# A change to a kernel

A Trainium2 kernel in raw Bass. Each change is traced through the code before it is run; then its result is given, and at the end why.

## The inputs

From the reference program:

~~~python
D_MODEL = 1024
BATCH = 1
SEQ = 256
DEPTH = 2
CHUNK = 64
N_META = 16
Q_BLOCK = 128
EPS = 1e-5
N_A_LAYERS = DEPTH // 2
N_B_LAYERS = DEPTH - N_A_LAYERS
DIFF_HEAD_DIM = 64
DIFF_HEADS = D_MODEL // (2 * DIFF_HEAD_DIM)
DIFF_V_DIM = 2 * DIFF_HEAD_DIM
ROPE_THETA = 500000.0
ROT_DIM = DIFF_HEAD_DIM // 4
MLA_HEADS = D_MODEL // 64
MLA_NOPE = 64
MLA_ROPE = 32
MLA_V = 64
Q_LORA = 3 * D_MODEL // 8
KV_LORA = D_MODEL // 4
MLA_ROPE_THETA = 10000.0
D_FF = 128 * ((8 * D_MODEL // 3 + 127) // 128)
CONV_W = 3
HEAD_DIM = 64
N_HEADS_A = D_MODEL // (2 * HEAD_DIM)
N_HEADS_B = D_MODEL // (2 * HEAD_DIM)
N_KV_B = N_HEADS_B // 4
N_HEADS_C = D_MODEL // HEAD_DIM
WINDOW_B = 128
DILATION_PAIRS = ((128, 1), (512, 4), (2048, 16))
BLOCK = 128
D_FF_2 = 4 * D_MODEL
EPS_2 = 1e-6
EVEN_IN_WIDTH = 3 * N_HEADS_A * HEAD_DIM + N_HEADS_B * HEAD_DIM + 2 * N_KV_B * HEAD_DIM
EVEN_MIX_WIDTH = (N_HEADS_A + N_HEADS_B) * HEAD_DIM
ODD_MIX_WIDTH = N_HEADS_C * HEAD_DIM
def setup_inputs(seed=0):
    out = dict(first_inputs(seed))
    for name, value in second_inputs(seed + 1).items():
        if name != "x":
            out[name + "_2"] = value
    return out
def setup_inputs(seed=0):
    import zlib
    import numpy as np
    out = dict(_drawn_inputs(seed))
    spreads = {}
    factors = {'a_sub_norm': 2.834,
     'kv_norm': 8.0,
     'kv_a_norm': 8.0,
     'b_attn_norm': 8.0,
     'b_q_a_norm': 8.0,
     'ffn_norm': 2.823,
     'ffn_conv_b': 8.0,
     'g_mix_2': 4.286,
     'a_q_gain_2': 8.0,
     'a_k_gain_2': 8.0,
     'b_q_gain_2': 8.0,
     'b_k_gain_2': 8.0,
     'c_q_gain_2': 8.0,
     'c_k_gain_2': 8.0,
     'b_sinks_2': 24.304}
    for name, (base, spread) in spreads.items():
        noise = np.random.default_rng([zlib.crc32(name.encode()), seed]).standard_normal(out[name].shape)
        drawn = base * np.exp(spread * noise) if base else spread * noise
        out[name] = __import__('jax').numpy.asarray(drawn.astype(out[name].dtype))
    for name, factor in factors.items():
        out[name] = (out[name] * factor).astype(out[name].dtype)
    return out
~~~

## The kernel

This version passes the check below. Parts that the changes do not touch are left out, as marked.

~~~python
from contextlib import ExitStack
import numpy as np
import concourse.bass as bass
from concourse import mybir
F32 = mybir.dt.float32
F32R = mybir.dt.float32r
ALU = mybir.AluOpType
ACT = mybir.ActivationFunctionType
AX = mybir.AxisListType
ds = bass.ds
P = 128
D = 1024
META = 16
SEQ = 256
T = META + SEQ
KC = D // P
# ... lines 17 to 19 left out
RAW = 4
SPL = 2
SLOT = 2048
BANK = 512
EPS1, EPS2 = 1e-5, 1e-6
HEAD = 6
LAM_INIT = 0.8 - 0.6
NEG = -1e30
BIG = 3e38
LAG = {"A": 2, "B": 1, "E": 1, "O": 1}
def columns(*parts):
    at, where = 0, {}
    for name, n in parts:
        where[name] = at
        at += n
    return where, at
VEC, NVEC = columns(("a_attn", 8), ("kv", 8), ("b_attn", 8), ("ffn0", 8), ("ffn1", 8), ("final", 8),
# ... lines 37 to 39 left out
CST, NCST = columns(("ident", P), ("upper", P), ("heads", P), ("cosA", T), ("sinA", T), ("cosQ", T),
                    ("sinQ", T), ("cosK", T), ("sinK", T), ("mask1", 416), ("mask2", 384))
LINEARS = (
    ("a_qk",      8, 1, 16,  8, 128,  256,    0, T,   "rope",  "A"),
    ("a_v",       4, 1,  8,  8, 128,  256,    0, T,   "copy",  "A"),
    ("a_o",       4, 1,  8,  8, 128,  256,    0, T,   "res",   "D"),
    ("in0",      22, 1, 44,  8, 128,  256,    0, T,   "gated", "AG"),
    ("out0",     16, 2,  8, 11, 128,  128,    0, T,   "res",   "D"),
    ("dkv",       1, 1,  2,  8, 128,  256,    0, T,   "copy",  "A"),
    ("dkr",       1, 1,  1,  8,  32,   32,    0, T,   "rope",  "A"),
    ("dq",        2, 1,  3,  8, 128,  256,    0, T,   "copy",  "A"),
    ("ukv",       2, 1, 16,  2, 128, 1024,    0, T,   "kv",    "AD"),
    ("uq",        4, 1, 16,  3,  96,  384,    0, T,   "rope",  "A"),
    ("b_o",       4, 1,  8,  8, 128,  256,   14, T - 14, "res", "D"),
    ("in1",      22, 1, 44,  8, 128,  256,   14, T - 14, "gated", "AG"),
    ("out1",     16, 2,  8, 11, 128,  128, META, SEQ, "res",   "D"),
    ("e_qk",      7, 1, 13,  8, 128,  256, META, SEQ, "plain", "D"),
    ("e_v",       3, 1,  5,  8, 128,  256, META, SEQ, "copy",  "A"),
# ... lines 58 to 69 left out
def stages():
    made, sizes, turn, freed = {}, [], 0, {"A": 0, "D": 0, "G": HEAD}
    before = None
    for name, n, spg, blocks, kcs, mw, row, first, tokens, kind, by in LINEARS:
        st = Part()
        st.name, st.slots, st.spg, st.blocks, st.kcs, st.mw = name, n, spg, blocks, kcs, mw
        st.first, st.n, st.kind, st.by = first, tokens, kind, by
        st.slot0, st.turn, st.before = len(sizes), turn, before
        st.per = row // mw
        st.width = [min(st.per, blocks - j * st.per) * mw if spg == 1 else mw for j in range(n)]
        sizes += [kcs * w for w in st.width]
        st.step = 2 if spg == 2 else 1
        st.turns = blocks * st.step
        turn += st.turns
        st.freed = {}
# ... lines 85 to 87 left out
        st.freed_end = {e: freed[e] for e in by}
        st.per_body = 4 if spg == 2 else 4 * st.per
        st.banks = 8 if kind == "gated" else 4
        st.loops = (n - 2) // 4 if (n - 2) // 4 >= 2 else 0
        made[name] = before = st
    return made, sizes
def ge(eng, sem, i, a, c):
    if isinstance(i, int):
        if i * a + c > 0:
            eng.wait_ge(sem, i * a + c)
# ... lines 98 to 104 stand in the diff
        def sem(name):
            return ctx.enter_context(nc.semaphore(name))
# ... lines 107 to 118 left out
        cst = sb("cst", NCST)
        vec = sb("vec", NVEC)
        ones = sb("ones", P)
# ... lines 122 to 143 left out
        oB2 = overlay("B2_", ("xb_hi", KC * T, F32R), ("xb_lo", KC * T, F32R), ("k", 16 * T, F32),
                      ("q", 16 * T, F32), ("V", 3 * D, F32), ("c", 5 * T, F32), ("c_hi", 5 * T, F32R),
                      ("c_lo", 5 * T, F32R))
        oG = overlay("G_", ("g_hi", 32 * SEQ, F32R), ("g_lo", 32 * SEQ, F32R), ("relu", 2 * SEQ, F32),
                     ("gate", 2 * SEQ, F32))
        oE = overlay("E_", ("qk", 13 * SEQ, F32), ("k2", 10 * SEQ, F32), ("vT", 5 * SEQ, F32), ("V", 2 * 640, F32),
                     ("O", 2 * D, F32), *SOFT, ("bias", 4 * 384, F32), ("nsq", 2 * SEQ, F32),
# ... lines 151 to 157 stand in the diff
        def bank(b, lo=0, n=BANK, parts=slice(0, P)):
            return ps[parts, b * BANK + lo:b * BANK + lo + n]
        def c_(name, lo=0, n=None, parts=slice(0, P)):
            at = CST[name] + lo
            return cst[parts, at:at + n]
# ... lines 163 to 169 stand in the diff
        head_sq = sem("head_sq")
        scored = sem("scored")
        turned = sem("turned")
        mixed = sem("mixed")
# ... lines 174 to 179 stand in the diff
        silued = sem("silued")
        g_rounded = sem("g_rounded")
        lned = sem("lned")
        rstd_made = sem("rstd_made")
        x_rounded = sem("x_rounded")
        exped = sem("exped")
# ... lines 186 to 191 stand in the diff
        lo_made = sem("lo_made")
# ... lines 193 to 197 left out
        gated = sem("gated")
        g_rest = sem("g_rest")
        scaled = sem("scaled")
        x_rest = sem("x_rest")
# ... lines 202 to 206 left out
        dve_meta = sem("dve_meta")
# ... lines 208 to 210 left out
        cosed = sem("cosed")
        squared = sem("squared")
        ssq = sem("ssq")
        k_rope = sem("k_rope")
        bias_made = sem("bias_made")
        set_up = sem("set_up")
        k2_zeroed = sem("k2_zeroed")
        freed = {"A": freedA, "D": freedD, "G": gated}
        count = {s.name: HEAD for s in (silued, conved, gated, g_rest)}
# ... lines 220 to 223 left out
        def norm(gain, e, dim, src, chunks, first, n, dst=None, extra_ssq=True):
            p = Part()
            p.gain, p.eps, p.dim, p.src, p.chunks = gain, e, dim, src, chunks
            p.first, p.n, p.dst, p.rstd = first, n, dst, None
            if extra_ssq:
                p.ssq, p.squared, p.summed = take(ssq, chunks), take(squared, chunks - 1), take(summed, 1)
                p.lned, p.rstd = take(lned, 1), take(rstd_made, 1)
            p.scaled = take(scaled, chunks)
            if dst != "h":
                p.rounded, p.rest = take(x_rounded, chunks), take(x_rest, chunks)
            return p
# ... lines 235 to 266 left out
        N = {}
# ... lines 268 to 274 left out
        N["ffn0"] = norm("ffn0", 0, D, "h", KC, 0, T)
        for name, l in (("in0", 0), ("in1", 1)):
            st = ST[name]
            st.layer = l
            st.conved, st.gated = take(conved, 3 * NF1), take(gated, NF1)
            st.silued = take(silued, NF1)
        N["kv"] = norm("kv", 0, D, "h", KC, 0, T)
        N["b_attn"] = norm("b_attn", 0, D, "h", KC, 0, T, dst="xb", extra_ssq=False)
        N["kv_a"] = norm("kv_a", 0, 256, "ckv", 2, 0, T, dst="ckv")
        N["q_a"] = norm("q_a", 0, 384, "cq", 3, 0, T, dst="cq")
        atB = attention(oB, "B", 16, 1, 64, 96 ** -0.5, True, 8, D)
        xB = split_x(KC)
        N["ffn1"] = norm("ffn1", 0, D, "h", KC, 14, T - 14)
        N["final"] = norm("final", 0, D, "h", KC, META, SEQ, dst="h")
        N["mix0"] = norm("mix0", 1, D, "h", KC, META, SEQ)
        atE = attention(oE, "E", 16, 1, 64, 64 ** -0.5, False, 5, 640)
# ... lines 291 to 310 left out
        FG_D, FG_A, FG_P = take(dve_meta, 5), take(act_meta, 2), take(pe_meta, 2)
        for a, st, n, e in ((atE, ST["e_qk"], 13, 1), (atO, ST["f_qk"], 16, 1)):
# ... lines 313 to 321 left out
        def from_x(ready):
            return (lambda k, n: xpair(k, n)), x_rest, ready
        def from_cols(hi_t, lo_t, stride, s, ready, chunk0=0):
            return (lambda k, n: (hi_t[:, (chunk0 + k) * stride:(chunk0 + k) * stride + n],
                                  lo_t[:, (chunk0 + k) * stride:(chunk0 + k) * stride + n])), s, ready
        src = {
            "a_qk": from_x(N["a_attn"].rest), "a_v": from_x(N["a_attn"].rest), "a_o": from_x(xA.rest),
            "in0": from_x(N["ffn0"].rest), "in1": from_x(N["ffn1"].rest),
            "out0": from_cols(oF["g_hi"], oF["g_lo"], T, g_rest, ST["in0"].g_rest),
            "out1": from_cols(oF["g_hi"], oF["g_lo"], T, g_rest, ST["in1"].g_rest),
            "dkv": from_x(N["kv"].rest), "dkr": from_x(N["kv"].rest),
            "dq": from_cols(oB2["xb_hi"], oB2["xb_lo"], T, x_rest, N["b_attn"].rest),
            "ukv": from_cols(oB2["c_hi"], oB2["c_lo"], T, x_rest, N["kv_a"].rest),
            "uq": from_cols(oB2["c_hi"], oB2["c_lo"], T, x_rest, N["q_a"].rest, 2),
            "b_o": from_x(xB.rest),
            "e_qk": from_x(N["mix0"].rest), "e_v": from_x(N["mix0"].rest), "e_o": from_x(xE.rest),
            "up0": from_x(N["mlp0"].rest), "up1": from_x(N["mlp1"].rest),
            "down0": from_cols(oG["g_hi"], oG["g_lo"], SEQ, g_rest, ST["up0"].g_rest),
# ... lines 340 to 415 left out
        def _(sp):
# ... lines 417 to 435 left out
            for k in range(KC):
                sp.wait_ge(freedD, last.freed["D"] + 2 * (k + 1))
                sp.dma_start(out[k], hcol(k, META, SEQ)).then_inc(stored, 16)
            sp.wait_ge(stored, 16 * KC)
        @block.tensor
        def _(pe):
# ... lines 442 to 448 left out
            def slot(st, i, j, first):
# ... lines 450 to 461 left out
                for c, b in order:
                    turn = (k0 + b) * st.step
                    if b not in waited:
# ... lines 465 to 472 stand in the diff
                    kc = jj * st.kcs + c
# ... lines 474 to 483 left out
                    mm = passes(target, s, slice(w0, w0 + st.mw), xs, kc == 0, kc == st.spg * st.kcs - 1)
                    if c == st.kcs - 1:
                        mm.then_inc(done, 1)
            def linear(st):
                if st.before:
                    for e in st.before.by:
                        pe.wait_ge(freed[e], st.before.freed_end[e])
                if st.kind == "forget":
                    return forget_gate(st)
                if st.loops:
                    for j in range(4):
                        slot(st, 0, j, True)
                    with pe.Fori(1, st.loops) as i:
                        for j in range(4):
                            slot(st, i, j, False)
                    done_slots = 4 * st.loops
                else:
                    done_slots = 0
                for j in range(done_slots, st.slots):
# ... lines 503 to 508 stand in the diff
                    if u >= 2:
                        pe.wait_ge(n_ln, q.at + u - 1)
                    pe.matmul(bank(5 + u % 2, 0, SEQ), c_("heads", 0, P), q.o["nsq"][:, (u % 2) * SEQ:(u % 2 + 1) * SEQ],
                              start=True, stop=True).then_inc(head_sq, 1)
            def norm_sum(n):
                pe.wait_ge(ssq, n.ssq + n.chunks)
                pe.matmul(bank(4, 0, n.n), ones[:, :], acc[:, 0:n.n], start=True, stop=True).then_inc(summed, 1)
            def forget_gate(st):
                pe.wait_ge(lo_made, 2 * (st.slot0 + 1))
                at = (st.slot0 % SPL) * SLOT
                for c in range(KC):
                    pe.wait_ge(x_rest, N["mix1"].rest + c + 1)
                for t in range(2):
                    for c in range(KC):
                        hi_x, lo_x = (x[:, t * P:t * P + P] for x in xpair(c, SEQ))
                        hi_w, lo_w = (w[:, at + c * 16:at + c * 16 + 16] for w in (w_hi, w_lo))
                        to = bank(7, 16 * t, 16)
                        pe.matmul(to, hi_x, hi_w, start=c == 0, stop=False)
                        pe.matmul(to, lo_x, hi_w, start=False, stop=False)
                        mm = pe.matmul(to, hi_x, lo_w, start=False, stop=c == KC - 1)
                mm.then_inc(done, 1)
            def forget_sums():
                lf = oO["lf"]
                pe.wait_ge(dve_meta, FG_D + 3)
                pe.matmul(bank(4, 0, 16), c_("upper", 0, P), lf[:, 0:16], start=True, stop=True)
                pe.matmul(bank(4, 16, 16), ones[:, :], lf[:, 0:16], start=True, stop=False)
                pe.matmul(bank(4, 16, 16), c_("upper", 0, P), lf[:, 16:32], start=False, stop=True).then_inc(pe_meta, 1)
                to = slice(0, 16)
# ... lines 537 to 542 stand in the diff
                if a.meta and unit == v_by(a, a.meta_at[0]):
                    pe.wait_ge(dve_meta, a.md + 2)
# ... lines 545 to 554 left out
            def scores(a, u):
                for m in range(a.maps):
                    if u >= 2:
                        pe.wait_ge(maxed, a.maxed + 2 * (a.maps * (u - 2) + m + 1))
# ... lines 559 to 570 stand in the diff
                    pe.wait_ge(combined, a.combined + u + 1)
                else:
# ... lines 573 to 577 left out
                for t in range(2):
                    col, nk = s_cols(a, u, 0, t)
# ... lines 580 to 587 left out
            def mix(a, u):
# ... lines 589 to 595 left out
                for t in range(2):
# ... lines 597 to 602 left out
                    for x, (l, r) in enumerate(parts):
                        mm = pe.matmul(bank(6, t * a.dv, a.dv), l, r, start=x == 0, stop=x == len(parts) - 1)
                mm.then_inc(mixed, 1)
            def meta_queries(a, u):
                if u in a.meta_at:
                    pe.wait_ge(v_out, a.v_out + v_by(a, u))
                if u == a.meta_at[0]:
                    for m in range(a.maps):
                        for v in range(a.heads):
                            q, k = qk_of(a, v, m, 0, META)
                            mm = pe.matmul(bank(7, (m * a.heads + v) * META, META, slice(0, META)), q, k, start=True, stop=True)
# ... lines 614 to 669 left out
            pe.wait_ge(consts_in, 48)
# ... lines 671 to 674 left out
            for e in ST["a_v"].by:
                pe.wait_ge(freed[e], ST["a_v"].freed_end[e])
            pe.wait_ge(roped, ST["a_qk"].rope + 16)
            attend(atA, xA)
            linear(ST["a_o"])
            norm_sum(N["ffn0"])
            linear(ST["in0"])
            linear(ST["out0"])
            norm_sum(N["kv"])
            linear(ST["dkv"])
            linear(ST["dkr"])
            linear(ST["dq"])
            norm_sum(N["kv_a"])
            linear(ST["ukv"])
            norm_sum(N["q_a"])
            linear(ST["uq"])
            for e in ST["uq"].by:
                pe.wait_ge(freed[e], ST["uq"].freed_end[e])
            pe.wait_ge(roped, ST["uq"].rope + 16)
            pe.wait_ge(k_rope, 2)
            attend(atB, xB)
            linear(ST["b_o"])
            norm_sum(N["ffn1"])
# ... lines 698 to 703 left out
            pe.wait_ge(freedA, ST["e_v"].freed_end["A"])
# ... lines 705 to 713 left out
            forget_sums()
# ... lines 715 to 722 stand in the diff
            linear(ST["up1"])
            linear(ST["down1"])
        @block.scalar
        def _(act):
            def split(s0, i, half, st=None, turns=0):
# ... lines 728 to 733 left out
                to, fr = (s0 % SPL) * SLOT, (s0 % RAW) * SLOT
                act.activation(w_hi[:, to + a:to + b], raw[:, fr + a:fr + b], ACT.Copy).then_inc(hi_made, 1)
# ... lines 736 to 739 left out
            def slot(st, i, j):
# ... lines 741 to 744 left out
                else:
                    for k in ks:
                        if st.kind in ("rope", "copy"):
                            b = k % 4
                            ge(act, done, i, pb, st.turn + k + 1)
                            if st.kind == "rope":
                                ge(act, roped, i, pb, st.rope + k - 1)
                                to = rope_buf(st, "tmp", k, st.mw)
                            else:
                                to = blk(st.name, i, pb, k, st.n)
# ... lines 755 to 774 left out
                if st.kind == "relu2":
                    for k in ks:
                        ge(act, gated, i, pb, st.gated + k + 1)
                        act.activation(oG["g_hi"][:, ds(i * (pb * SEQ) + k * SEQ, SEQ)], oG["gate"][:, (k % 2) * SEQ:(k % 2 + 1) * SEQ],
                                       ACT.Copy).then_inc(g_rounded, 1)
            def gated_a(st, i, j):
# ... lines 781 to 784 left out
                act.activation(oF["abuf"][:, at:at + st.n], bank(2 * j % st.banks, 0, st.n), ACT.Copy).then_inc(freedA, 1)
# ... lines 786 to 791 left out
            def gated_hi(st, i, j):
                n = T if st.layer == 0 else SEQ
                ge(act, gated, i, 4, st.gated + j + 1)
                act.activation(oF["g_hi"][:, ds(i * (4 * T) + j * T, n)], oF["gate"][:, (j % 2) * T:(j % 2) * T + n],
                               ACT.Copy).then_inc(g_rounded, 1)
            def linear(st):
                if st.loops:
                    with act.Fori(0, st.loops) as i:
                        for j in range(4):
                            slot(st, i, j)
                for j in range(4 * st.loops, st.slots):
                    slot(st, 0, j)
# ... lines 804 to 809 stand in the diff
                    act.wait_ge(freedD, q.ready + u + 1)
# ... lines 811 to 813 left out
            def head_rstd(q, units):
                for u in units:
# ... lines 816 to 819 left out
                    act.activation(q.o["nln"][:, b:b + SEQ], bank(5 + u % 2, 0, SEQ), ACT.Ln, scale=1.0 / 64,
                                   bias=eps[:, 1:2]).then_inc(n_ln, 1)
                for u in units:
# ... lines 823 to 826 left out
                    act.activation(q.o["nrs"][:, b:b + SEQ], q.o["nln"][:, b:b + SEQ], ACT.Exp, scale=-0.5).then_inc(n_rs, 1)
            def norm_rstd(n):
                act.wait_ge(summed, n.summed + 1)
                act.activation(ln_v[:, 0:n.n], bank(4, 0, n.n), ACT.Ln, scale=1.0 / n.dim,
                               bias=eps[:, n.eps:n.eps + 1]).then_inc(lned, 1)
                act.wait_ge(lned, n.lned + 1)
                act.activation(rstd[:, 0:n.n], ln_v[:, 0:n.n], ACT.Exp, scale=-0.5).then_inc(rstd_made, 1)
            def norm_hi(n):
                for c in range(n.chunks):
                    act.wait_ge(scaled, n.scaled + c + 1)
                    act.activation(norm_dst(n, c)[0], xn[:, (c % 2) * T:(c % 2) * T + n.n], ACT.Copy).then_inc(x_rounded, 1)
            def probs(a, u):
                for m in range(a.maps):
                    for t in range(2):
                        col, nk = s_cols(a, u, m, t)
                        k = stat_col(a, u, m, t)
                        act.wait_ge(maxed, a.maxed + k + 1)
                        view = a.o["S"][:, col:col + nk]
# ... lines 845 to 851 left out
            def v_store(a, unit):
                act.wait_ge(v_turned, a.v_turned + unit + 1)
                to = a.o["V"][:, 0:2 * a.vwidth].rearrange("p (t c) -> p t c", t=2)[:, :, unit * P:unit * P + P]
# ... lines 855 to 918 left out
            act.wait_ge(consts_in, 48)
# ... lines 920 to 927 left out
            norm_rstd(N["ffn0"])
            norm_hi(N["ffn0"])
            act.preload_act_table(ACT.Silu)
            linear(ST["in0"])
            act.preload_act_table_set("natural_log_exp_and_others")
            linear(ST["out0"])
            norm_rstd(N["kv"])
            norm_hi(N["kv"])
            norm_hi(N["b_attn"])
            linear(ST["dkv"])
            linear(ST["dkr"])
            linear(ST["dq"])
            norm_rstd(N["kv_a"])
            norm_hi(N["kv_a"])
            linear(ST["ukv"])
            norm_rstd(N["q_a"])
            norm_hi(N["q_a"])
            linear(ST["uq"])
            attend(atB, xB)
            linear(ST["b_o"])
            norm_rstd(N["ffn1"])
            norm_hi(N["ffn1"])
# ... lines 950 to 967 left out
            act.wait_ge(dve_meta, FG_D + 1)
            act.activation(oO["ez"][:, :], oO["az"][:, :], ACT.Exp, scale=-1.0).then_inc(act_meta, 1)
            act.wait_ge(dve_meta, FG_D + 2)
            act.activation(oO["az"][:, :], oO["ez"][:, :], ACT.Ln).then_inc(act_meta, 1)
# ... lines 972 to 980 left out
        def _(dve):
            def split(s0, i, half):
# ... lines 983 to 985 left out
                to, fr = (s0 % SPL) * SLOT, (s0 % RAW) * SLOT
# ... lines 987 to 1011 left out
                        dve.tensor_tensor(oG["gate"][:, (k % 2) * SEQ:(k % 2 + 1) * SEQ], bank(b, 0, SEQ),
                                          oG["relu"][:, (k % 2) * SEQ:(k % 2 + 1) * SEQ], ALU.mult).then_inc(gated, 1)
# ... lines 1014 to 1057 left out
                dve.tensor_tensor(oF["gate"][:, at:at + n], bank((2 * j + 1) % st.banks, 0, n), oF["silu"][:, at:at + n],
                                  ALU.mult).then_inc(gated, 1)
# ... lines 1060 to 1063 left out
            def linear(st):
                if st.kind == "gated" and st.layer == 0:
                    for b in range(2):
                        dve.memset(oF["abuf"][:, b * (T + 2):b * (T + 2) + 2], 0.0).then_inc(dve_meta, 1)
                    dve.wait_ge(dve_meta, st.zeroed + 2)
                if st.loops:
                    with dve.Fori(0, st.loops) as i:
                        for j in range(4):
                            slot(st, i, j)
                for j in range(4 * st.loops, st.slots):
                    slot(st, 0, j)
                    if st.name in ("e_qk", "e_v", "f_qk", "f_v"):
                        head_scale(*qkn_units(st, j, 2))
# ... lines 1077 to 1089 left out
            def norm_scale(n):
                if n.rstd is not None:
                    dve.wait_ge(rstd_made, n.rstd + 1)
                def scale(c):
                    if n.dst != "h":
                        ge(dve, x_rest, 0, 0, n.rest + max(0, c - 1))
                    to = hcol(c, n.first, n.n) if n.dst == "h" else xn[:, (c % 2) * T:(c % 2) * T + n.n]
                    dve.scalar_tensor_tensor(to, norm_src(n, c), v_(n.gain, c), rstd[:, 0:n.n],
                                             ALU.mult, ALU.mult).then_inc(scaled, 1)
                def rest(c):
                    hi, lo = norm_dst(n, c)
                    dve.wait_ge(x_rounded, n.rounded + c + 1)
                    dve.tensor_tensor(lo, xn[:, (c % 2) * T:(c % 2) * T + n.n], hi.bitcast(F32),
                                      ALU.subtract).then_inc(x_rest, 1)
                scale(0)
                for c in range(1, n.chunks):
                    scale(c)
                    if n.dst != "h":
                        rest(c - 1)
                if n.dst != "h":
                    rest(n.chunks - 1)
# ... lines 1111 to 1243 left out
            dve.wait_ge(consts_in, 48)
            for q in range(2):
                at = VEC["lam"] + 128 * q
                dve.tensor_tensor_reduce(lam_t[:, 0:64], vec[:, at:at + 64], vec[:, at + 64:at + 128], 1.0, 0.0,
                                         ALU.mult, ALU.add, lam[:, q:q + 1]).then_inc(dve_meta, 1)
# ... lines 1249 to 1253 left out
            dve.tensor_scalar(lam[:, 5:6], lam[:, 4:5], -LAM_INIT, None, ALU.add).then_inc(dve_meta, 1)
# ... lines 1255 to 1263 left out
            linear(ST["a_o"])
            norm_scale(N["ffn0"])
            linear(ST["in0"])
            linear(ST["out0"])
            norm_scale(N["kv"])
            norm_scale(N["b_attn"])
            linear(ST["dkv"])
            linear(ST["dkr"])
            linear(ST["dq"])
            norm_scale(N["kv_a"])
            linear(ST["ukv"])
            norm_scale(N["q_a"])
            linear(ST["uq"])
            attend(atB, xB)
            linear(ST["b_o"])
            norm_scale(N["ffn1"])
            linear(ST["in1"])
            linear(ST["out1"])
            norm_scale(N["final"])
# ... lines 1283 to 1292 left out
            dve.wait_ge(done, ST["fg"].turn + 1)
            z3 = oO["z"][:, :].rearrange("p (t c) -> p t c", t=2)
            dve.tensor_tensor(z3, bank(7, 0, 32).rearrange("p (t c) -> p t c", t=2),
                              vec[:, VEC["forget"]:VEC["forget"] + 16].unsqueeze(1).broadcast_to([P, 2, 16]),
                              ALU.add).then_inc(freedD, 1)
            dve.wait_ge(freedD, ST["fg"].freed["D"] + 1)
            dve.scalar_tensor_tensor(oO["az"][:, :], oO["z"][:, :], -1.0, oO["z"][:, :], ALU.mult, ALU.max).then_inc(dve_meta, 1)
            dve.wait_ge(act_meta, FG_A + 1)
            dve.tensor_scalar(oO["ez"][:, :], oO["ez"][:, :], 1.0, None, ALU.add).then_inc(dve_meta, 1)
            dve.wait_ge(act_meta, FG_A + 2)
            dve.scalar_tensor_tensor(oO["lf"][:, :], oO["z"][:, :], 0.0, oO["az"][:, :], ALU.min, ALU.subtract).then_inc(dve_meta, 1)
            linear(ST["f_qk"])
            dve.wait_ge(pe_meta, FG_P + 1)
            dve.tensor_scalar(oO["c8"][:, :], bank(4, 0, 32), 8.0, None, ALU.mult).then_inc(dve_meta, 1)
            dve.wait_ge(pe_meta, FG_P + 2)
            dve.tensor_scalar(oO["cT"][0:16, :], bank(7, 0, SEQ, slice(0, 16)), -8.0, None, ALU.mult).then_inc(dve_meta, 1)
# ... lines 1309 to 1315 left out
        def _(pool):
            def squares(n, ready, at, step=1):
                if n.summed:
                    pool.wait_ge(summed, n.summed)
                for c in range(n.chunks):
                    pool.wait_ge(ready, at + (c + 1) * step)
                    view = norm_src(n, c)
                    if c == 0:
                        pool.tensor_tensor(acc[:, 0:n.n], view, view, ALU.mult).then_inc(ssq, 1)
                        continue
                    pool.wait_ge(ssq, n.ssq + c)
                    pool.tensor_tensor(sq[:, 0:n.n], view, view, ALU.mult).then_inc(squared, 1)
                    pool.wait_ge(squared, n.squared + c)
                    pool.tensor_tensor(acc[:, 0:n.n], acc[:, 0:n.n], sq[:, 0:n.n], ALU.add).then_inc(ssq, 1)
            def cosines(st):
                def one(i, k):
                    ge(pool, freedA, i, 8, st.freed["A"] + k + 1)
                    ge(pool, roped, i, 8, st.rope + k - 1)
                    pool.tensor_tensor(rope_buf(st, "rot", k, st.mw), rope_buf(st, "tmp", k, st.mw),
                                       c_("cos" + TAB[st.name], 0, T, slice(0, st.mw)), ALU.mult).then_inc(cosed, 1)
                for k in range(st.blocks):
                    one(0, k)
            def residual_squares(n, st):
                squares(n, freedD, st.freed["D"], st.step)
# ... lines 1340 to 1342 left out
            pool.memset(eps[:, 1:2], EPS2).then_inc(set_up, 1)
            squares(N["a_attn"], consts_in, 48, 0)
            cosines(ST["a_qk"])
            residual_squares(N["ffn0"], ST["a_o"])
            residual_squares(N["kv"], ST["out0"])
            pool.wait_ge(freedA, ST["dkv"].freed["A"])
            squares(N["kv_a"], freedA, ST["dkv"].freed["A"])
            cosines(ST["dkr"])
            squares(N["q_a"], freedA, ST["dq"].freed["A"])
            pool.wait_ge(roped, ST["dkr"].rope + 1)
            pool.wait_ge(done, ST["ukv"].turn)
            pool.wait_ge(ssq, N["q_a"].ssq + 3)
            pool.tensor_copy(oB["k"][64:96, 0:8 * T].rearrange("p (h t) -> p h t", t=T),
                             kr[0:32, :].unsqueeze(1).broadcast_to([32, 8, T])).then_inc(k_rope, 1)
            pool.tensor_copy(oB["k"][64:96, 8 * T:16 * T].rearrange("p (h t) -> p h t", t=T),
                             kr[0:32, :].unsqueeze(1).broadcast_to([32, 8, T])).then_inc(k_rope, 1)
            pool.wait_ge(k_rope, 2)
            cosines(ST["uq"])
            residual_squares(N["ffn1"], ST["b_o"])
            residual_squares(N["final"], ST["out1"])
            squares(N["mix0"], scaled, N["final"].scaled)
            for u in range(16):
                if u == 0:
                    pool.wait_ge(done, ST["e_qk"].turn)
# ... lines 1367 to 1369 left out
                pool.dma_start(oE["bias"][:, (u % 4) * 384:(u % 4) * 384 + 384], even_bias[u]).then_inc(bias_ring[u % 4], 16)
            residual_squares(N["mlp0"], ST["e_o"])
# ... lines 1372 to 1386 stand in the diff
    packed = np.zeros((len(SIZES), P, SLOT), np.float32)
    for st in ST.values():
# ... lines 1389 to 1401 left out
def constants():
    cst = np.zeros((P, NCST), np.float32)
    def put(name, a, row=0):
        cst[row:row + a.shape[0], CST[name]:CST[name] + a.shape[1]] = a
    put("ident", np.eye(P))
    put("upper", np.triu(np.ones((P, P))))
    put("heads", np.kron(np.eye(2), np.ones((64, 64))))
    cos, sin = rope_rows(500000.0, 8)
    for name in ("cosA", "cosQ", "cosK"):
        put(name, np.ones((P, T)))
    for row in (0, 64):
        put("cosA", cos, row), put("sinA", sin, row)
    cos, sin = rope_rows(10000.0, 16)
    put("cosQ", cos, 64), put("sinQ", sin, 64)
    put("cosK", cos), put("sinK", sin)
    pos = np.arange(T)
    chunk = np.where(pos < META, 0, 1 + (pos - META) // 64)
    see = chunk[None, :] <= chunk[:, None]
    put("mask1", np.where(np.concatenate([see[META:META + P, :META + P], see[META + P:]], axis=1), 0, NEG))
    t = np.arange(SEQ)
    dist = t[:, None] - t[None, :]
    both = lambda m: np.concatenate([m[:P, :P], m[P:]], axis=1)
    put("mask2", both(np.where(dist >= 0, 0, NEG)))
    slopes = 2.0 ** (-8.0 * np.arange(1, 17) / 16)
    times = sum(((dist % d == 0) & (dist <= w)).astype(int) for w, d in ((128, 1), (512, 4), (2048, 16)))
    times = np.where(dist >= 0, times, 0)
    bias = np.zeros((16, P, 384), np.float32)
    for u in range(16):
        if u < 8:
            b = np.where(times > 0, -slopes[8 + u] * dist + np.log(np.maximum(times, 1)), NEG)
# ... lines 1432 to 1439 stand in the diff
        vec[:, VEC[name] + at:VEC[name] + at + a.shape[1]] = a
    col = lambda v: v.reshape(-1, P).T
    for name, v in (("a_attn", i["a_attn_norm"]), ("kv", i["kv_norm"]), ("b_attn", i["b_attn_norm"]),
# ... lines 1443 to 1457 left out
def kernel(**inputs):
# ... lines 1459 to 1464 left out
    w = {
# ... lines 1466 to 1473 left out
        "fg": odd[:, 3072:], "f_qk": odd[:, :2048], "f_v": odd[:, 2048:3072], "f_o": i["w_out_odd_2"][0],
        "up1": i["w_up_2"][1], "down1": i["w_down_2"][1],
# ... lines 1476 to 1484 stand in the diff
    program(nc, *args, out)
    r = _run(nc, [{"in_" + k: a for k, a in arrays.items()}], core_ids=[0])
    y = r.results[0]["out"].reshape(KC, P, SEQ).transpose(2, 0, 1).reshape(1, SEQ, D)
    return np.ascontiguousarray(y)
~~~

## The check

Each version is built for the chip and then run in the instruction-level simulator with its race detector on. The run must end, and the outputs must be finite and agree with the reference within bounds. A version can fail by a data race, a semaphore race, a deadlock, NaN or inf, wrong values, a read of memory that it has not written, or a refusal by the build. The simulator fills memory that was never written with NaN and refuses most reads of bytes that still belong to an earlier tile.

## Change 1, to the kernel above

~~~diff
--- before.py
+++ after.py
@@ -98,7 +98,7 @@
     else:
         assert c > 0, c
         eng.wait_ge(sem, i * a + c)
-def program(nc, tokens, weights, vecs, consts, even_bias, onehot, out):
+def program(nc, tokens, weights, vecs, consts, even_bias, out):
     ST, SIZES = stages()
     NSLOTS = len(SIZES)
     with ExitStack() as ctx:
@@ -151,7 +151,7 @@
                      ("nln", 2 * SEQ, F32), ("nrs", 2 * SEQ, F32), ("es", 32, F32))
         oO = overlay("O_", ("qk", 16 * SEQ, F32), ("k2", 16 * SEQ, F32), ("vT", 8 * SEQ, F32), ("V", 2 * D, F32),
                      ("O", 2 * D, F32), *SOFT, ("bias", 4 * 384, F32), ("nsq", 2 * SEQ, F32),
-                     ("nln", 2 * SEQ, F32), ("nrs", 2 * SEQ, F32), ("onehot", 16 * P, F32),
+                     ("nln", 2 * SEQ, F32), ("nrs", 2 * SEQ, F32), ("cs", 16 * SEQ, F32),
                      ("cT", SEQ, F32), ("z", 32, F32), ("az", 32, F32), ("ez", 32, F32),
                      ("lf", 32, F32), ("c8", 32, F32))
         ps = ctx.enter_context(nc.psum_tensor("ps", [P, 8 * BANK], F32))
@@ -163,7 +163,7 @@
         def v_(name, k=0, parts=slice(0, P)):
             return vec[parts, VEC[name] + k:VEC[name] + k + 1]
         landed = [sem(f"landed{i}") for i in range(RAW)]
-        consts_in, bias_in, onehot_in, stored = (sem(n) for n in ("consts_in", "bias_in", "onehot_in", "stored"))
+        consts_in, stored = sem("consts_in"), sem("stored")
         bias_ring = [sem(f"bias_ring{i}") for i in range(4)]
         done = sem("done")
         summed = sem("summed")
@@ -174,6 +174,7 @@
         v_turned = sem("v_turned")
         o_turned = sem("o_turned")
         pe_meta = sem("pe_meta")
+        spread = sem("spread")
         row_turn = sem("row_turn")
         hi_made = sem("hi_made")
         freedA = sem("freedA")
@@ -186,6 +187,7 @@
         o_out = sem("o_out")
         v_out = sem("v_out")
         act_meta = sem("act_meta")
+        spread_out = sem("spread_out")
         n_sq = sem("n_sq")
         n_ln = sem("n_ln")
         n_rs = sem("n_rs")
@@ -465,8 +467,10 @@
                         waited.add(b)
                         if not (first and turn < st.banks):
                             if st.kind == "gated":
-                                ge(pe, freedA, i, 4, st.freed["A"] + j - 3)
-                                ge(pe, gated, i, 4, st.freed["G"] + j - 3)
+                                if b == 0:
+                                    ge(pe, freedA, i, 4, st.freed["A"] + j - 3)
+                                else:
+                                    ge(pe, gated, i, 4, st.freed["G"] + j - 3)
                             else:
                                 for e in st.by:
                                     ge(pe, freed[e], i, 4 * (1 if st.spg == 2 else st.per), st.freed[e] + turn - 3)
@@ -503,6 +507,8 @@
                     slot(st, 0, j, done_slots == 0)
                     if st.name in ("e_qk", "e_v", "f_qk", "f_v"):
                         head_sums(*qkn_units(st, j, 1))
+                    if st.name == "f_v":
+                        spread_sums(j)
             def head_sums(q, units):
                 for u in units:
                     pe.wait_ge(n_sq, q.at + u + 1)
@@ -537,6 +543,17 @@
                 pe.matmul(bank(7, 0, P, to), lf[:, 0:16], c_("upper", 0, P), start=True, stop=True)
                 pe.matmul(bank(7, P, P, to), lf[:, 0:16], ones[:, :], start=True, stop=False)
                 pe.matmul(bank(7, P, P, to), lf[:, 16:32], c_("upper", 0, P), start=False, stop=True).then_inc(pe_meta, 1)
+            def spread_sums(j):
+                if j == 0:
+                    pe.wait_ge(dve_meta, FG_D + 5)
+                for u in range(4 * j, 4 * j + 4):
+                    if u >= 4 and u % 2 == 0:
+                        pe.wait_ge(spread_out, u // 2 - 1)
+                    mm = pe.matmul(bank((4, 7)[u // 2 % 2], u % 2 * SEQ, SEQ),
+                                   cst[0:16, CST["ident"] + u:CST["ident"] + u + 1].broadcast_to([16, P]),
+                                   oO["cT"][0:16, :], start=True, stop=True)
+                    if u % 2:
+                        mm.then_inc(spread, 1)
             def turn_v(a, unit):
                 if unit >= 1:
                     pe.wait_ge(v_out, a.v_out + unit)
@@ -559,12 +576,7 @@
                     for t, (q0, nk, col) in enumerate(a.tiles):
                         q, _ = qk_of(a, u, m, q0, P)
                         _, k = qk_of(a, u, m, a.off, nk)
-                        to = bank(m * 2 + u % 2, col, nk)
-                        gate = a.name == "O"
-                        mm = pe.matmul(to, q, k, start=True, stop=not gate)
-                        if gate:
-                            mm = pe.matmul(to, oO["onehot"][0:16, u * P:u * P + P], oO["cT"][0:16, 0:nk],
-                                           start=False, stop=True)
+                        mm = pe.matmul(bank(m * 2 + u % 2, col, nk), q, k, start=True, stop=True)
                     mm.then_inc(scored, 1)
             def turn_p(a, u):
                 if a.maps == 2:
@@ -715,8 +727,7 @@
             linear(ST["f_v"])
             pe.wait_ge(freedA, ST["f_v"].freed_end["A"])
             pe.wait_ge(qk_done, atO.qkn.at + 16)
-            pe.wait_ge(dve_meta, FG_D + 5)
-            pe.wait_ge(onehot_in, 16)
+            pe.wait_ge(spread_out, 8)
             attend(atO, xO)
             linear(ST["f_o"])
             norm_sum(N["mlp1"])
@@ -804,6 +815,11 @@
                     if st.name in ("e_qk", "e_v", "f_qk", "f_v"):
                         head_squares(*qkn_units(st, j, 0))
                         head_rstd(*qkn_units(st, j, 1))
+                    if st.name == "f_v":
+                        for v in (2 * j, 2 * j + 1):
+                            act.wait_ge(spread, v + 1)
+                            act.activation(oO["cs"][:, v * 2 * SEQ:(v + 1) * 2 * SEQ], bank((4, 7)[v % 2]), ACT.Copy)\
+                               .then_inc(spread_out, 1)
             def head_squares(q, units):
                 for u in units:
                     b = (u % 2) * SEQ
@@ -1372,15 +1388,15 @@
             residual_squares(N["mix1"], ST["down0"])
             pool.wait_ge(done, ST["fg"].turn)
             pool.memset(oO["k2"][:, :], 0.0).then_inc(k2_zeroed, 1)
-            pool.dma_start(oO["onehot"][0:16, :], onehot).then_inc(onehot_in, 16)
             pool.wait_ge(dve_meta, FG_D + 4)
             for u in range(16):
+                pool.wait_ge(spread_out, u // 2 + 1)
                 if u >= 4:
                     pool.wait_ge(maxed, atO.maxed + 2 * (u - 3))
                 for t, (_, nk, col) in enumerate(atO.tiles):
                     view = oO["bias"][:, (u % 4) * 384 + col:(u % 4) * 384 + col + nk]
-                    pool.tensor_scalar(view, c_("mask2", col, nk), oO["c8"][:, 16 * t + u:16 * t + u + 1], None,
-                                       ALU.add).then_inc(bias_made, 2)
+                    pool.scalar_tensor_tensor(view, oO["cs"][:, u * SEQ:u * SEQ + nk], oO["c8"][:, 16 * t + u:16 * t + u + 1],
+                                              c_("mask2", col, nk), ALU.add, ALU.add).then_inc(bias_made, 2)
             residual_squares(N["mlp1"], ST["f_o"])
 def pack_weights(w):
     ST, SIZES = stages()
@@ -1432,8 +1448,7 @@
         else:
             b = np.where((dist >= 0) & (dist < 128), -slopes[u - 8] * dist, NEG)
         bias[u] = both(np.where(b > NEG, 8 * b, NEG))
-    onehot = np.kron(np.eye(16), np.ones((1, P))).astype(np.float32)
-    return cst, bias, onehot
+    return cst, bias
 def pack_vectors(i):
     vec = np.zeros((P, NVEC), np.float32)
     def put(name, a, at=0):
@@ -1476,9 +1491,9 @@
     }
     tokens = np.concatenate([i["meta_tokens"], i["x"][0]], axis=0)
     tokens = np.ascontiguousarray(tokens.reshape(T, KC, P).transpose(2, 1, 0).reshape(P, KC * T))
-    cst, bias, onehot = constants()
+    cst, bias = constants()
     arrays = {"tokens": tokens, "weights": pack_weights(w), "vecs": pack_vectors(i), "consts": cst,
-              "even_bias": bias, "onehot": onehot}
+              "even_bias": bias}
     nc = _bacc.Bacc("TRN2", target_bir_lowering=False, num_devices=1)
     args = [nc.dram_tensor("in_" + k, a.shape, F32, kind="ExternalInput").ap() for k, a in arrays.items()]
     out = nc.dram_tensor("out", (KC, P, SEQ), F32, kind="ExternalOutput").ap()
~~~

### Trace

1. Hunks in order.
 - `program` signature: `onehot` is dropped.
 - `oO`: `onehot` (16·P = 2048 columns) becomes `cs` (16·SEQ = 4096). `cT`, `z` and the rest move up by 2048.
 - Semaphores: `bias_in` and `onehot_in` go; `spread` (PE) and `spread_out` (ACT) come.
 - PE slot: for "gated", b == 0 waits `freedA` only and the other block waits `gated` only.
 - PE `linear`: `spread_sums(j)` after `head_sums` for f_v. It writes banks 4 and 7 and reads `ident` and `cT`.
 - PE `scores`: the gate matmul is gone.
 - PE before attend O: waits on FG_D + 5 and `onehot_in` give way to `spread_out` 8.
 - ACT `linear`: f_v copies banks 4/7 to `cs`.
 - Pool: the onehot DMA is gone; the bias becomes a `scalar_tensor_tensor` of `cs`, `c8` and `mask2`.
 - Host: onehot is dropped in `constants` and in `arrays`.

2. Gated waits. Slot j fills banks 2j%8 and (2j+1)%8. Who reads the first? `act.activation(oF["abuf"]..., bank(2 * j % st.banks, 0, st.n), ACT.Copy).then_inc(freedA, 1)`. Who reads the second? The DVE multiply of `bank((2 * j + 1) % st.banks...)`, which increments `gated`. First trips: turns 0..7 are below 8, so there is no wait. At i=1, j=0 the waits are freedA ≥ base+1 and gated ≥ base+1, which are the readers of banks 0 and 1 in slot 0. At i=1, j=3 both are base+4, for slot 3 and banks 6 and 7. At i=4, j=3 both are base+16, for slot 15. In the tail with i=0, j=20 gives base+17, for slot 16, whose banks 32%8=0 and 1 match 40%8=0 and 1. Each bank keeps the wait of its printed reader. The convolution lines are left out; the printed copy places its input in `abuf`. The next stage still waits on every `freed_end` of `by`="AG".

3. Values of `spread_sums`. The stationary operand is `cst[0:16, ident+u]` broadcast to [16,128], so element [k,m] is 1 only at k=u. The product at [m,n] is cT[u,n] on all 128 partitions. Both operands are fp32, start at partition 0 and have K=16; each output is 256 fp32 columns inside one bank. The step-0 pattern stays in dim 1, and dim 0 steps one row. `ident` arrived under `consts_in` 48.

4. Is f_v four slots with no loop? Its LINEARS row is left out, but `f_v` is `odd[:, 2048:3072]`, eight 128-wide blocks; at two blocks per slot that is four slots, and (4−2)//4 = 0 loops. Then j = 0..3 gives u = 0..15, and `spread` ends at 8.

5. PE/ACT handshake on banks 4 and 7. j=0: u=0,1 go to bank 4 (spread 1) and u=2,3 to bank 7 (spread 2), with no spread_out wait. j=1: u=4 waits spread_out ≥ 1 (v=0, bank 4 read) and u=6 waits ≥ 2 (v=1, bank 7). j=3: u=12 waits ≥ 5 (v=4, bank 4) and u=14 waits ≥ 6 (v=5, bank 7). ACT at v waits spread ≥ v+1, which the odd-u matmul carries; the Trainium skill's page on TensorE says matmuls complete in program order, so the even half has landed too. While ACT reads bank 4, PE writes, of these two banks, only bank 7, so no bank collision arises. The second `start=True` in a bank clears written-bits, not data, and nothing accumulates across the halves.

6. Earlier users of banks 4 and 7. `forget_sums` left gate sums there, read by DVE into `c8` (FG_D+4) and `cT` (FG_D+5). `pe.wait_ge(dve_meta, FG_D + 5)` precedes u=0 and covers both reads and the RAW on `cT`. The count is az 1, ez 2, lf 3, c8 4, cT 5, matching `take(dve_meta, 5)`. f_v blocks use banks 0..3 and `head_sums` uses 5 and 6, so neither overlaps.

7. Deadlock question: PE in f_v slot 0 now waits for DVE. DVE reaches `cT` after `linear(f_qk)` and needs pe_meta FG_P+2, issued in `forget_sums`, which PE runs before. DVE's f_qk work needs ACT's f_qk work and PE's f_qk results, all ahead of this wait. Any head_sq wait of ACT in slot j comes before `spread`, and PE issues `head_sums` before `spread_sums`. PE at j needs at most spread_out 2j, produced in ACT's slot j−1. No cycle appears in the printed lines; the split lead on DVE is left out.

8. ACT destination: v writes columns 512v..512v+511, so u=2v is at u·256 and u=2v+1 follows. v=7 ends at 4096, the exact size. Copy is in every activation set, so Exp/Ln tables are untouched.

9. Do older tenants of those bytes interfere? `cs` begins at 17408 plus SOFT. `oG` totals 16384+1024 = 17408, so it ends before. `oB2` ends at 20208, but its readers ran in phase B; ACT's wait on `spread` follows PE work much later, ordered through the stage waits. `z` is written after `done` of fg, as before.

10. Pool. u=0 and u=1 wait spread_out 1; u=15 waits 8. Each reads `cs` at u·256 for nk=128 or 256, written by copy u//2. `c8` is covered by FG_D+4. The reuse guard of the four bias buffers, `maxed` at u ≥ 4, remains. All operands are SBUF, fp32, 128 partitions, so Pool's ban on PSUM is respected. Whether this engine form is accepted is not stated by the Trainium skill; its GPSIMD page covers two-input elementwise work in general. `bias_made` still gains 2 per tile. PE waits for all 8 spread_out before attention, and ACT's copies need nothing that Pool does behind its `spread_out` waits, so Pool closes no cycle.

11. Arithmetic. Formerly score + cT[u,key] + (mask + c8). Now score + (cT + c8 + mask). Column t·16+u of `c8`, the −8 factor and tile widths 128 and 256 are unchanged, and every score matmul now has start and stop True. NEG stays finite. The sum only associates differently, so values hold.

12. Removed waits before attend O. FG_D+5 is now implied: PE already passed it at j=0. `onehot_in` has no reader left. Banks 4 and 7 are free for attention because all eight copies finished at `spread_out` 8.

13. Names and arguments. The `arrays` order is tokens, weights, vecs, consts, even_bias, and the signature agrees. `bias_in` has no printed use; even bias uses `bias_ring`.

14. Space. `oO` without SOFT is 21920 columns, 87680 bytes, and grows by 8 KiB. SOFT and several allocations are left out, so a total cannot be formed. Large printed consumers (weight buffers, likely 16384 columns, and `cst` 2816) make it a real but unproven pressure against about 208 KiB.

15. Weighing. No certain fault was met. The riskiest new access is the rewrite of banks 4 and 7 by PE, closed by `pe.wait_ge(spread_out, u // 2 - 1)` and, at first use, by `FG_D + 5`. What stays open is a build refusal, from the 8 KiB growth or from the Pool instruction. The forecast is that the version passes.

Verdict before the run: it passes the check (chance of passing: 77 in 100).

### Result

The version was refused by the build.

~~~text
ValueError: I-16018: Engine Pool is invalid for TensorScalarPtr instruction. Must be DVE. A scalar_tensor_tensor runs only on the Vector engine (DVE), and the compiler refuses the program. Use nc.vector.scalar_tensor_tensor
  line 1500, in kernel: program(nc, *args, out)
  line 1331, in program: @block.gpsimd
  line 1398, in _: pool.scalar_tensor_tensor(view, oO["cs"][:, u * SEQ:u * SEQ + nk], oO["c8"][:, 16 * t + u:16 * t + u + 1],
~~~

## Trying a fix

The message refuses `pool.scalar_tensor_tensor` at line 1398: a TensorScalarPtr with two tensor inputs belongs on DVE. Lines 1331 and 1500 only locate the Pool block and the `program` call. Step 10 left this form open. The change replaced the accepted `pool.tensor_scalar`, which added `c8` to `mask2`, by one call that adds `cs` too. A repair can form the same three-term sum from accepted Pool forms: that `tensor_scalar`, then the `tensor_tensor` already used in `squares`. The second reads what the first wrote, so a completion wait must stand between them. A new semaphore supplies it, and `bias_made` keeps its 2 per tile, now on the final add. Moving the sum to DVE would disturb its attention order. No other printed Pool line uses the refused call.

~~~diff
--- before.py
+++ after.py
@@ -216,4 +216,5 @@
         k_rope = sem("k_rope")
         bias_made = sem("bias_made")
+        bias_masked = sem("bias_masked")
         set_up = sem("set_up")
         k2_zeroed = sem("k2_zeroed")
@@ -1396,6 +1397,8 @@
                 for t, (_, nk, col) in enumerate(atO.tiles):
                     view = oO["bias"][:, (u % 4) * 384 + col:(u % 4) * 384 + col + nk]
-                    pool.scalar_tensor_tensor(view, oO["cs"][:, u * SEQ:u * SEQ + nk], oO["c8"][:, 16 * t + u:16 * t + u + 1],
-                                              c_("mask2", col, nk), ALU.add, ALU.add).then_inc(bias_made, 2)
+                    pool.tensor_scalar(view, c_("mask2", col, nk), oO["c8"][:, 16 * t + u:16 * t + u + 1], None,
+                                       ALU.add).then_inc(bias_masked, 1)
+                    pool.wait_ge(bias_masked, 2 * u + t + 1)
+                    pool.tensor_tensor(view, view, oO["cs"][:, u * SEQ:u * SEQ + nk], ALU.add).then_inc(bias_made, 2)
             residual_squares(N["mlp1"], ST["f_o"])
 def pack_weights(w):
~~~

Both replacement forms already occur on Pool. The wait runs from 1 to 32, one step per tile, and each count comes from the instruction just before it, so it cannot block. The `maxed` guard still precedes the first write of a reused buffer, and `bias_made` rises only when the full sum stands. The new risks are one more semaphore and a race or value fault that the refusal hid. The PE, ACT and DVE blocks were already traced before this Pool line, which favours a pass. Chance of passing: 86 in 100.

The patched version passed the check.

The run confirms that the refusal is gone and that the ordered pair of Pool instructions passes; it was not run on a chip. The patch cures the fault and keeps `cs` and `spread_sums`. It gives up the single fused call: each tile takes two instructions with a wait between. "Both replacement forms already occur on Pool" holds of the kernel before change 1, but no printed line of the failing version bears it out for `tensor_scalar`: change 1 had replaced the one printed Pool use. "Moving the sum to DVE would disturb its attention order" guesses at left-out lines.

## Why change 1 failed

The rule comes from the builder's message: a `scalar_tensor_tensor` is accepted only on the Vector engine, wherever its operands lie and whatever their dtype. Before the change, `cT` entered the scores through the gate matmul, so Pool had only `mask2` and `c8` to add, and a `tensor_scalar` with one tensor input did that. Because the refusal came while the program was being traced, the failing version's semaphores and values were never tested.

On a chip. The build refuses this version, so no program exists and nothing reaches a chip.

The trace in hindsight. Step 10 met the deciding question, left it open and moved on to counts and deadlock. Step 15 kept "a build refusal, from the 8 KiB growth or from the Pool instruction" open, yet forecast a pass. The checks of memory, dtype and partitions in step 10 say nothing of whether a tensor, a per-partition scalar and a second tensor may share one Pool instruction.

The printed code gave a clue, though not the rule. Every other printed `scalar_tensor_tensor` is on `dve`: in `norm_scale` and in the `az` and `lf` lines. In the kernel before the change, Pool's printed compute calls are `tensor_tensor`, `tensor_scalar`, `tensor_copy` and `memset`. The new line was the only fused one on Pool.

The column and byte sums of steps 9 and 14 recount correctly. The patched version keeps the `oO` growth of step 14 and passes, so the space worry was unfounded.

To carry over. When a change replaces a Pool instruction by a fused one, check that the builder accepts that exact instruction on Pool before tracing its data. A `scalar_tensor_tensor` is refused on Pool and accepted only on the Vector engine.
